# A change to a kernel

A Trainium2 kernel in raw Bass. Each change is traced through the code before it is run; then its result is given, and at the end why.

## The inputs

From the reference program:

~~~python
D_MODEL = 1024
BATCH = 1
SEQ = 1024
DEPTH = 2
GRID_W = 64
CTX_LEN = 256
EPS = 1e-6
NEG_INF = -1e30
HEAD_DIM = 64
N_Q_HEADS = (D_MODEL // 2) // HEAD_DIM
N_KV_HEADS = N_Q_HEADS // 4
Q_GROUP = N_Q_HEADS // N_KV_HEADS
WINDOW = 128
BLOCK = 128
ROPE_BASE = 10000.0
ATT_WIDTH = N_Q_HEADS * HEAD_DIM
KV_WIDTH = N_KV_HEADS * HEAD_DIM
GM_WIDTH = D_MODEL // 2
GM_GROUPS = 8
GM_GROUP_DIM = GM_WIDTH // GM_GROUPS
CHUNK = 128
Q_END = ATT_WIDTH
KV_END = Q_END + 2 * KV_WIDTH
IN_WIDTH = KV_END + 2 * GM_WIDTH
MIX_WIDTH = ATT_WIDTH + GM_WIDTH
POOL_SIZES = (2, 4, 8, 16)
POOL_GROUPS = len(POOL_SIZES)
POOL_GROUP_DIM = D_MODEL // POOL_GROUPS
D_FF_DENSE = 256 * ((8 * D_MODEL // 3 + 255) // 256)
N_EXPERTS = 8
TOP_K = 2
D_FF_EXPERT = 7 * D_MODEL // 2
N_EVEN = (DEPTH + 1) // 2
N_ODD = DEPTH // 2
kernel_name = "hybrid_window_gmlp_pool_moe_dit"
_drawn_inputs = setup_inputs
def setup_inputs(seed: int = 0) -> dict:
    key = jax.random.key(seed)
    ks = jax.random.split(key, 24)
    D = D_MODEL
    f32 = jnp.float32
    nrm = lambda k, shp, s: jax.random.normal(k, shp, f32) * s
    return {
        "x": nrm(ks[0], (BATCH, SEQ, D), 1.0),
        "c": nrm(ks[1], (BATCH, D), 1.0),
        "ctx": nrm(ks[2], (BATCH, CTX_LEN, D), 1.0),
        "c_ctx": nrm(ks[3], (D,), 1.0),
        "w_ada": nrm(ks[4], (DEPTH, D, 6 * D), D ** -0.5),
        "b_ada": nrm(ks[5], (DEPTH, 6 * D), 0.02),
        "w_in": nrm(ks[6], (N_EVEN, D, IN_WIDTH), D ** -0.5),
        "attn_sink": nrm(ks[7], (N_EVEN, N_Q_HEADS), 1.0),
        "gm_gain": 1.0 + nrm(ks[8], (N_EVEN, GM_WIDTH), 0.1),
        "gm_w_s": nrm(ks[9], (N_EVEN, GM_GROUPS, CHUNK, CHUNK), CHUNK ** -0.5),
        "gm_b_s": 1.0 + nrm(ks[10], (N_EVEN, GM_GROUPS, CHUNK), 0.1),
        "w_out": nrm(ks[11], (N_EVEN, MIX_WIDTH, D), MIX_WIDTH ** -0.5),
        "ffn_w_gate": nrm(ks[12], (N_EVEN, D, D_FF_DENSE), D ** -0.5),
        "ffn_w_up": nrm(ks[13], (N_EVEN, D, D_FF_DENSE), D ** -0.5),
        "ffn_w_down": nrm(ks[14], (N_EVEN, D_FF_DENSE, D), D_FF_DENSE ** -0.5),
        "pool_w": nrm(ks[15], (N_ODD, POOL_GROUPS, POOL_GROUP_DIM, POOL_GROUP_DIM), POOL_GROUP_DIM ** -0.5),
        "pool_scale": 1.0 + nrm(ks[16], (N_ODD, D), 0.1),
        "router_w": nrm(ks[17], (N_ODD, D, N_EXPERTS), D ** -0.5),
        "moe_w_gate": nrm(ks[18], (N_ODD, N_EXPERTS, D, D_FF_EXPERT), D ** -0.5),
        "moe_w_up": nrm(ks[19], (N_ODD, N_EXPERTS, D, D_FF_EXPERT), D ** -0.5),
        "moe_w_down": nrm(ks[20], (N_ODD, N_EXPERTS, D_FF_EXPERT, D), D_FF_EXPERT ** -0.5),
        "final_gain": 1.0 + nrm(ks[21], (D,), 0.1),
    }
def setup_inputs(seed=0):
    import zlib
    import numpy as np
    out = dict(_drawn_inputs(seed))
    spreads = {}
    factors = {'attn_sink': 31.127}
    for name, (base, spread) in spreads.items():
        noise = np.random.default_rng([zlib.crc32(name.encode()), seed]).standard_normal(out[name].shape)
        drawn = base * np.exp(spread * noise) if base else spread * noise
        out[name] = __import__('jax').numpy.asarray(drawn.astype(out[name].dtype))
    for name, factor in factors.items():
        out[name] = (out[name] * factor).astype(out[name].dtype)
    return out
~~~

## The kernel

This version passes the check below. Parts that the changes do not touch are left out, as marked.

~~~python
from contextlib import ExitStack
import numpy as np
import concourse.bass as bass
from concourse import mybir
P = 128
D = 1024
SEQ = 1024
CTX_LEN = 256
DEPTH = 2
GRID_W = 64
EPS = 1e-6
NEG_INF = -1e30
HEAD = 64
Q_HEADS = D // 2 // HEAD
# ... lines 15 to 17 left out
GM_GROUPS = 8
WINDOW = 128
POOL_SIZES = (2, 4, 8, 16)
# ... lines 21 to 23 left out
N_EXPERTS = 8
TOP_K = 2
# ... lines 26 to 31 stand in the diff
CHUNK_FF = 256
FB = CHUNK_FF // P
TOKENS = 512
TILES_PASS = TOKENS // P
# ... lines 36 to 77 left out
    def sem(name):
        used.append(nc.alloc_semaphore(f"{phase}_{name}"))
        return used[-1]
    ctx.callback(clear)
    return sem
def modulation_phase(nc, mod, dram, keep, first_load):
    F, R = mybir.dt.float32, mybir.dt.float32r
    ACT, ALU = mybir.ActivationFunctionType, mybir.AluOpType
    ctx = ExitStack()
    with ctx:
        def sb(n, s, d=F):
            return ctx.enter_context(nc.sbuf_tensor(f"mod_{n}", s, d))
# ... lines 90 to 94 left out
        sem = phase_semaphores(nc, ctx, "mod")
# ... lines 96 to 105 left out
        eps = sb("eps", [P, 1])
        root = sb("root", [P, TX + TC])
        rstd = sb("rstd", [P, TX + TC])
# ... lines 109 to 141 left out
        def _(pe):
# ... lines 143 to 152 left out
            def columns(n):
# ... lines 154 to 180 left out
        def _(act):
# ... lines 182 to 184 left out
            for g, (first, tiles, _) in enumerate(GROUPS):
# ... lines 186 to 191 left out
                act.activation(root[:, first:first + tiles], sums[:, first:first + tiles], ACT.Sqrt, scale=1.0 / D,
                               bias=eps[:, 0:1]).then_inc(rooted, 1)
# ... lines 194 to 253 left out
def projection_phase(nc, w_in, w_ada, dram, keep):
    F, R = mybir.dt.float32, mybir.dt.float32r
    ACT, ALU = mybir.ActivationFunctionType, mybir.AluOpType
    ctx = ExitStack()
    with ctx:
        def sb(n, s, d=F):
            return ctx.enter_context(nc.sbuf_tensor(f"proj_{n}", s, d))
# ... lines 261 to 265 left out
        sem = phase_semaphores(nc, ctx, "proj")
        W = 256
        w_hi = [sb(f"w_hi{i}", [P, KD, W], R) for i in range(2)]
        def in_place(n, s):
            raw = nc.alloc_sbuf_tensor_at(f"proj_raw_{n}", s, F, offset=nc.sbuf_base)
            return sb(n, s, R), raw
# ... lines 272 to 285 left out
        summed, pick_ok, vec_mm, vec_out = (sem(n) for n in ("summed", "pick_ok", "vec_mm", "vec_out"))
# ... lines 287 to 496 left out
def attention_phase(nc, sink, w_ada, dram, keep):
    F, R = mybir.dt.float32, mybir.dt.float32r
    ACT, ALU, AX = mybir.ActivationFunctionType, mybir.AluOpType, mybir.AxisListType
    ctx = ExitStack()
    with ctx:
        def sb(n, s, d=F):
            return ctx.enter_context(nc.sbuf_tensor(f"att_{n}", s, d))
        def ps(n, s):
            return ctx.enter_context(nc.psum_tensor(f"att_{n}_ps", s, F))
        sem = phase_semaphores(nc, ctx, "att")
        CTX = TC * P
        GROUP = Q_HEADS // (KV_WIDTH // HEAD)
# ... lines 509 to 548 left out
        def _(pe):
            def score(s):
                n, h = STEPS[s]
                first, last, at = band(n)
                side = h // GROUP
# ... lines 554 to 577 left out
            def value(g, quarter):
                n, h = STEPS[g * GROUP]
                first, last, _ = band(n)
                side = h // (Q_HEADS // 2)
# ... lines 582 to 655 left out
        def _(act):
# ... lines 657 to 669 left out
            def copy_turned(s):
# ... lines 671 to 676 left out
                act.activation(prob_t[g % 2][:, 0:keys // P, h, :],
                               turn_ps[:, FAR:FAR + keys].rearrange("p (a q) -> p a q", q=P), ACT.Copy).then_inc(copied, 1)
# ... lines 679 to 685 left out
        def _(pool):
            for s, (n, h) in enumerate(STEPS):
                first, last, _ = band(n)
# ... lines 689 to 695 stand in the diff
    with ctx:
        def sb(n, s, d=F):
            return ctx.enter_context(nc.sbuf_tensor(f"mix_{n}", s, d))
        def ps(n, s):
            bank = ctx.enter_context(nc.psum_tensor(f"mix_{n}_ps", [P, 512], F))
# ... lines 701 to 703 left out
        sem = phase_semaphores(nc, ctx, "mix")
        GM = D // 2
        KB = 2
        BLOCKS = KD // KB
# ... lines 708 to 728 stand in the diff
        vec_ps, col_ps, gate_ps = y_ps[0], y_ps[2][:, 0:4 * VEC_ROWS].rearrange("p (j r) -> p j r", r=VEC_ROWS), (y_ps[3], y_ps[1])
        w_s_ld, gain_ld, vec_ld, bias_ld, x_ld = sem("w_s_ld"), sem("gain_ld"), sem("vec_ld"), sem("bias_ld"), [sem(f"x_ld{i}") for i in range(2)]
        w_ld, w_rounded, w_split = [sem(f"w_ld{b}") for b in range(BLOCKS)], sem("w_rounded"), sem("w_split")
        made, vec_mm, vec_ok, col_mm, gate_mm, gate_ok, mod_st = (
            sem(n) for n in ("made", "vec_mm", "vec_ok", "col_mm", "gate_mm", "gate_ok", "mod_st"))
        w_turned, w_copied, summed, rooted, rstd_ok, v_ok, mixed, gm_ok = (
            sem(n) for n in ("w_turned", "w_copied", "summed", "rooted", "rstd_ok", "v_ok", "mixed", "gm_ok"))
# ... lines 736 to 746 stand in the diff
        def _(sp):
            sp.dma_start(w_s[:, :, :], gm["w_s"].rearrange("a g t s -> t (a g) s")).then_inc(w_s_ld, 16)
            sp.dma_start(gain[:, :], gm["gain"][0, :].partition_broadcast(P)).then_inc(gain_ld, 16)
            blocks = gm["w_out"].rearrange("a (k p) f -> p (a k) f", p=P)
            for b in range(BLOCKS):
                k = slice(b * KB, (b + 1) * KB)
                sp.dma_start(w_raw[:, k, :], blocks[:, k, :]).then_inc(w_ld[b], 16)
                if b == 0:
                    at = 0
                    for layer, vectors in ((0, range(2, 6)), (1, range(6))):
                        rows = b_ada[layer, vectors[0] * D:(vectors[-1] + 1) * D].rearrange("(r d) -> r d", d=512)
# ... lines 758 to 773 stand in the diff
            pool.memset(first[:, :, :], 0.0).then_inc(made, 1)
            pool.wait_ge(made, 1)
            pool.memset(first[0:1, 0, :], 1.0)
# ... lines 777 to 789 stand in the diff
                for half in range(2):
                    row = 2 * i + half
                    pe.matmul(vec_ps[0:VEC_ROWS, :], keep["pick"][:, VEC_ROWS - 1 - row:2 * VEC_ROWS - 1 - row],
                              keep["mod_sum"][:, i - PROJ_VECTORS, half * 512:(half + 1) * 512],
                              start=(row == 2 * PROJ_VECTORS), stop=False)
            pe.matmul(vec_ps[0:VEC_ROWS, :], keep["ident"][0:VEC_ROWS, 0:VEC_ROWS], keep["vec_part"][:, :], start=False, stop=True)\
              .then_inc(vec_mm, 1)
# ... lines 797 to 803 left out
            for g in range(GM_GROUPS):
                if g >= 2:
                    pe.wait_ge(gm_ok, g - 1)
                pe.matmul(gm_ps[g % 2][:, :, :], w_s_t[:, g, :], keep["v_gm"][:, :, g * HEAD:(g + 1) * HEAD],
                          start=True, stop=True).then_inc(mixed, 1)
# ... lines 809 to 816 left out
            def turn(t):
                if t == 0:
                    pe.wait_ge(gm_ok, GM_GROUPS)
                if t >= 2:
                    pe.wait_ge(cat_split, 2 * (t - 1))
# ... lines 822 to 827 stand in the diff
                    pe.wait_ge(w_split, BLOCKS)
                    pe.wait_ge(gate_ok, 3)
# ... lines 830 to 835 stand in the diff
                        pe.matmul(bank[:, :], cat_hi[t % 2][:, k, :], w_hi[:, k, cols], start=(k == 0), stop=False)
                        pe.matmul(bank[:, :], cat_hi[t % 2][:, k, :], w_lo[:, k, cols], start=False, stop=False)
# ... lines 838 to 845 left out
        def _(act):
            act.wait_ge(summed, 2)
            act.activation(root[:, :], v_sum[:, :], ACT.Sqrt, scale=1.0 / GM, bias=eps[:, 0:1]).then_inc(rooted, 1)
            def round_w(b):
                k = slice(b * KB, (b + 1) * KB)
# ... lines 851 to 856 stand in the diff
            for b in range(1, BLOCKS):
                round_w(b)
            def round_cat(t):
                for half in range(2):
# ... lines 861 to 864 left out
                    act.activation(cat_hi[t % 2][:, 4 * half:4 * half + 4, :], by_feature(t, half), ACT.Copy)\
# ... lines 866 to 884 stand in the diff
            dve.memset(eps[:, :], EPS).then_inc(summed, 1)
            dve.tensor_tensor(v_sum[:, :], keep["v_sums"][:, :, 0], keep["v_sums"][:, :, 1], ALU.add).then_inc(summed, 1)
            dve.wait_ge(rooted, 1)
            dve.reciprocal(rstd[:, :], root[:, :]).then_inc(rstd_ok, 1)
# ... lines 889 to 891 left out
                dve.scalar_tensor_tensor(keep["v_gm"][:, t, :], keep["v_gm"][:, t, :], rstd[:, t:t + 1], gain[:, :],
                                         ALU.mult, ALU.mult).then_inc(v_ok, 1)
            def rest_w(b):
                k = slice(b * KB, (b + 1) * KB)
                dve.wait_ge(w_rounded, b + 1)
                dve.tensor_tensor(w_lo[:, k, :], w_raw[:, k, :], w_hi[:, k, :].bitcast(F), ALU.subtract).then_inc(w_split, 1)
            def vectors():
                dve.wait_ge(vec_mm, 1)
                dve.tensor_tensor(vec[:, :], vec_ps[0:VEC_ROWS, :], vec_bias[:, :], ALU.add).then_inc(vec_ok, 1)
# ... lines 901 to 937 left out
            for i, (layer, vector) in enumerate(REST_VECTORS):
                if vector >= 3:
                    cols = keep["ffn_cols"] if layer == 0 else keep["moe_cols"]
# ... lines 941 to 943 left out
            x.then_inc(gate_ok, 1)
# ... lines 945 to 953 stand in the diff
    F, R = mybir.dt.float32, mybir.dt.float32r
    ACT, ALU = mybir.ActivationFunctionType, mybir.AluOpType
    ctx = ExitStack()
    with ctx:
        def sb(n, s, d=F):
            return ctx.enter_context(nc.sbuf_tensor(f"pool_{n}", s, d))
# ... lines 960 to 964 left out
        sem = phase_semaphores(nc, ctx, "pool")
# ... lines 966 to 968 left out
        band, edge, weights, x_norm = (keep[n] for n in ("pool_band", "pool_edge", "pool_weights", "xn_rows"))
        shift, scale, gate, scales = (sb(n, [P, D]) for n in ("shift", "scale", "gate", "scales"))
# ... lines 971 to 979 left out
        gated = sb("gated", [P, D])
        sums, root, rstd = (sb(n, [P, 2 * TX]) for n in ("sums", "root", "rstd"))
        eps = sb("eps", [P, 1])
# ... lines 983 to 986 left out
        mod_ld, out_ld, x_st = (sem(n) for n in ("mod_ld", "out_ld", "x_st"))
# ... lines 988 to 1168 left out
def routing_phase(nc, router_w, dram, keep):
    F, I = mybir.dt.float32, mybir.dt.int32
    ACT, ALU, AX = mybir.ActivationFunctionType, mybir.AluOpType, mybir.AxisListType
    ctx = ExitStack()
    with ctx:
        def sb(n, s, d=F):
            return ctx.enter_context(nc.sbuf_tensor(f"route_{n}", s, d))
# ... lines 1176 to 1180 left out
        sem = phase_semaphores(nc, ctx, "route")
        E = N_EXPERTS
        router = sb("router", [P, KD, E])
        before = sb("before", [P, P])
        ones = sb("ones", [P, P])
        expert_of = sb("expert_of", [P, E])
# ... lines 1187 to 1282 left out
        def _(act):
            for i in range(2 * KD):
                k = i % KD
                act.wait_ge(turned, i + 1)
                act.activation(h[i][:, :], turn_ps[i % 3][:, :], ACT.Identity, scale=keep["moe_cols"][:, 0, k:k + 1],
                               bias=keep["moe_cols"][:, 1, k:k + 1]).then_inc(h_ok, 1)
# ... lines 1289 to 1387 left out
            dve.tensor_copy(keep["table"][:, :, :], table_f[0:1, :, :])
# ... lines 1389 to 1392 left out
def output_phase(nc, final_gain, dram, keep, out):
    F, I = mybir.dt.float32, mybir.dt.int32
    ACT, ALU = mybir.ActivationFunctionType, mybir.AluOpType
    ctx = ExitStack()
    with ctx:
        def sb(n, s, d=F):
            return ctx.enter_context(nc.sbuf_tensor(f"out_{n}", s, d))
        sem = phase_semaphores(nc, ctx, "out")
        EARLY = keep["out_early"].shape[1]
        N = TX + TILES_PASS
# ... lines 1403 to 1405 left out
        sums, root, rstd = (sb(n, [P, N]) for n in ("sums", "root", "rstd"))
        eps, warm = sb("eps", [P, 1]), sb("warm", [P, 1])
        ld, eps_ok, squared, rooted, ready, done = (sem(n) for n in ("ld", "eps_ok", "squared", "rooted", "ready", "done"))
        x_ld = keep["early_ld"] + [sem(f"x_ld{t}") for t in range(EARLY, TX)]
        stored, summed, written = sem("stored"), sem("summed"), sem("written")
# ... lines 1411 to 1440 left out
        def _(act):
            act.wait_ge(eps_ok, 1)
            act.activation(warm[:, :], eps[:, :], ACT.Sqrt)
            for t in range(N):
# ... lines 1445 to 1449 left out
                act.activation(root[:, t:t + 1], sums[:, t:t + 1], ACT.Sqrt, scale=1.0 / D, bias=eps[:, 0:1]).then_inc(rooted, 1)
        @block.vector
        def _(dve):
            dve.memset(eps[:, :], EPS).then_inc(eps_ok, 1)
            dve.wait_ge(ld, 16)
            for t in range(N):
                dve.wait_ge(rooted, t + 1)
# ... lines 1457 to 1463 stand in the diff
    gate_w, up_w, down_w = weights
    ctx = ExitStack()
    with ctx:
        def sb(n, s, d=F):
            return ctx.enter_context(nc.sbuf_tensor(f"{name}_{n}", s, d))
        def ps(n):
            return ctx.enter_context(nc.psum_tensor(f"{name}_{n}", [P, TOKENS], F))
        def in_place(n, s):
# ... lines 1472 to 1487 stand in the diff
        y_t = sb("y_t", [P, KD, TOKENS])
        if y_out is None:
            y_out = sb("y_out", [P, TILES_PASS, D])
# ... lines 1491 to 1494 left out
        g_loaded, u_loaded, d_loaded = ([sem(f"{n}_ld{i}") for i in range(2)] for n in "gud")
        x_loaded, all_stored = (sem(n) for n in ("x_ld", "all_st"))
        aside_ld = sem("aside_ld") if aside else None
# ... lines 1498 to 1500 left out
        x_turned, x_rounded, x_whole, x_split = (sem(n) for n in ("x_t", "x_rnd", "x_wh", "x_spl"))
# ... lines 1502 to 1507 stand in the diff
            return table is not None and width == P
        S0 = 0 if table is None else 16
        FETCHED = 0 if table is None else 1
        def wait_stored(eng, p, t):
            if table is not None or p:
                eng.wait_ge(y_stored[t], p * 16 + S0)
        weighed = sem("weighed") if table is not None else None
        scattered = sem("scattered") if table is not None else None
# ... lines 1516 to 1585 left out
        def _(sp):
            def pick(w, expert, lo_row, rows, lo_col, cols):
# ... lines 1588 to 1590 left out
            def load_in(p, c, par, expert):
                n = p * C + c
                sp.wait_ge(u_done, (n - 1) * FB + U0)
                sp.dma_start(raw_g[par][:, :, :], pick(gate_w, expert, 0, D, c * CHUNK_FF, CHUNK_FF)
                             .rearrange("(k p) f -> p k f", p=P)).then_inc(g_loaded[par], 16)
                sp.dma_start(raw_u[par][:, :, :], pick(up_w, expert, 0, D, c * CHUNK_FF, CHUNK_FF)
                             .rearrange("(k p) f -> p k f", p=P)).then_inc(u_loaded[par], 16)
# ... lines 1598 to 1601 left out
            def expert_of(p):
                if table is None:
                    return 0
                return sp.value_load(table[0:1, 0, bass.ds(p, 1)], min_val=0, max_val=gate_w.shape[0] - 1)
            def one_pass(p):
                expert = expert_of(p)
                def step(c, par):
                    load_in(p, c, par, expert)
                    load_down(p, c - 1, 1 - par, expert)
                chunk_pairs(sp, p, 1, C - 1, step)
# ... lines 1612 to 1618 stand in the diff
            pool.sem_inc(x_turned, X0)
            def fetch(p):
                pool.wait_ge(x_turned, p * KD + X0)
                for t in range(TILES_PASS):
                    rows_of(pool, p, t, x_rows[:, t, :]).then_inc(x_loaded, 16)
            def add_result(p):
                for t in range(TILES_PASS):
# ... lines 1626 to 1628 left out
                    pool.dma_start(y_rows(p, t), y_out[:, t, :], accum_op=ALU.add).then_inc(done[t], 16)
# ... lines 1630 to 1663 left out
            if table is not None:
                fetch(0)
                pool.memset(y_out[:, :, :], 0.0).then_inc(scattered, 1)
                pool.wait_ge(scattered, 1)
# ... lines 1668 to 1673 stand in the diff
                    follows = pool.value_load(table[0:1, 1, bass.ds(p + 1, 1)], min_val=0, max_val=len(WIDTHS))
                    with pool.If(follows > 0):
# ... lines 1676 to 1678 left out
            if aside:
                pool.wait_ge(aside_ld, 16 * len(aside))
        @block.tensor
        def _(pe):
            pe.sem_inc(u_done, U0)
            pe.sem_inc(y_done, Y0)
            def turn_rows(p, k):
                if k == 0:
                    if table is not None or p:
                        pe.wait_ge(x_loaded, (p + FETCHED) * TILES_PASS * 16)
                    pe.wait_ge(silu_done, p * C * FB + H0)
                    pe.wait_ge(h_whole, p * C * FB + H0)
                if k >= 4:
                    pe.wait_ge(x_whole, p * KD + k - 3)
                for t in range(TILES_PASS):
                    last = pe.transpose(x_ps[k % 4][:, t * P:(t + 1) * P], x_rows[:, t, k * P:(k + 1) * P],
                                        ident[:, :])
                last.then_inc(x_turned, 1)
# ... lines 1697 to 1753 left out
            def hidden_few(p, c, par):
                n = p * C + c
                early = type(c) is int and c < 2
# ... lines 1757 to 1798 left out
            def pass_of_few(p):
# ... lines 1800 to 1809 left out
                pe.sem_inc(y_turned, KD)
                return leaving
            def one_pass(p, width, narrow):
# ... lines 1813 to 1818 left out
                chunk_pairs(pe, p, 1, C - 1, step)
                leaving = pe.mark_branch_hint_location() if table is not None else None
# ... lines 1821 to 1828 stand in the diff
            act.sem_inc(silu_done, H0)
            act.sem_inc(y_left, O0)
            def round_up(n, par, raw, hi, loaded, rounded, freed, count):
                act.wait_ge(freed, count)
                act.wait_ge(loaded[par], (n - par) * 8 + 16)
                act.activation(hi[par][:, :, :], raw[par][:, :, :], ACT.Copy).then_inc(rounded, 1)
# ... lines 1835 to 1858 left out
            def ready_tokens(p):
                act.wait_ge(u_done, p * C * FB + U0)
                act.wait_ge(h_split, p * C * FB + H0)
                for k in range(KD):
                    act.wait_ge(x_turned, p * KD + k + 1 + X0)
                    act.wait_ge(x_split, p * KD + k - 1 + 2)
                    act.activation(x_full[:, k % 2, :], x_ps[k % 4][:, :], ACT.Identity,
                                   scale=columns[:, 0, k:k + 1], bias=columns[:, 1, k:k + 1]).then_inc(x_whole, 1)
                    act.wait_ge(x_whole, p * KD + k + 1)
                    act.activation(x[:, k, 0, :], x_full[:, k % 2, :], ACT.Copy).then_inc(x_rounded, 1)
# ... lines 1869 to 1894 left out
            def one_pass(p, width, narrow):
# ... lines 1896 to 1915 left out
                for t in range(TILES_PASS):
                    if t < tiles:
                        act.wait_ge(y_turned, p * KD + 2 * t + 1 + T0)
                        wait_stored(act, p, t)
                        if table is not None:
                            act.wait_ge(weighed, p + 1)
                        act.activation(y_out[:, t, 0:D // 2], y_ps[2 * t % 4][:, :], ACT.Copy, scale=weight_at(t))\
# ... lines 1923 to 1929 stand in the diff
                ready_tokens(0)
            each_width(act, "act", one_pass)
            ran = passes if table is None else act.value_load(table[0:1, 0, 15:16], min_val=1, max_val=passes)
            for t in range(TILES_PASS):
                act.wait_ge(y_stored[t], ran * 16 + S0 - 16 if table is not None else (passes - 1) * 16)
            act.sem_inc(all_stored, 1)
        @block.vector
        def _(dve):
# ... lines 1938 to 1940 left out
            else:
                dve.sem_inc(y_added, A0)
            dve.sem_inc(g_split, W0)
            dve.sem_inc(u_split, W0)
# ... lines 1945 to 1995 left out
            def split_tokens(p, k):
                dve.wait_ge(x_rounded, p * KD + k + 1)
                dve.tensor_tensor(x[:, k, 1, :], x_full[:, k % 2, :], x[:, k, 0, :].bitcast(F),
                                  ALU.subtract).then_inc(x_split, 1)
            def whole_few(p, c, par):
                n = p * C + c
                dve.wait_ge(silu_done, (n + 1) * FB + H0)
                gated = h_full[:, par, 0:CHUNK_FF]
# ... lines 2004 to 2033 left out
            def one_pass(p, width, narrow):
# ... lines 2035 to 2039 left out
                def step(c, par, share=2, rest_next=True):
# ... lines 2041 to 2054 left out
                    else:
                        rest_hidden(p, c, par, 0, width)
# ... lines 2057 to 2062 stand in the diff
                    rest_hidden(p, c, par, 1, width)
                    if share:
# ... lines 2065 to 2083 left out
                else:
                    dve.wait_ge(y_added, (p + 1) * C * KD + A0)
                    dve.sem_inc(y_whole, 1)
                tiles = -(-width // P)
                for t in range(tiles):
                    dve.wait_ge(y_turned, p * KD + 2 * t + 2 + T0)
                    wait_stored(dve, p, t)
                    if table is not None:
                        dve.wait_ge(weighed, p + 1)
                    dve.tensor_scalar(y_out[:, t, D // 2:D], y_ps[(2 * t + 1) % 4][:, :], weight_at(t), None, ALU.mult)\
                       .then_inc(y_right, TILES_PASS - tiles + 1 if t == tiles - 1 else 1)
                return leaving
# ... lines 2096 to 2104 stand in the diff
def backbone(nc, a, tables, out):
    F, R, I = mybir.dt.float32, mybir.dt.float32r, mybir.dt.int32
    dram = dict(tables)
    for name, shape, dtype in (("pool_mod", [4, D], F), ("x2", [SEQ, D], F), ("x3", [SEQ + TOKENS, D], F),
                               ("xn", [SEQ + TOKENS, D], F)):
        dram[name] = nc.dram_tensor(f"scratch_{name}", shape, dtype).ap()
    outer = ExitStack()
    with outer:
        outer.enter_context(nc.allow_non_contiguous_dma(reason="small vectors and tables, one number to a partition"))
        def sb(stack, n, s, d=F):
            return stack.enter_context(nc.sbuf_tensor(n, s, d))
        keep = {
            "ident": sb(outer, "ident", [P, P]),
            "ffn_cols": sb(outer, "ffn_cols", [P, 3, KD]),
# ... lines 2119 to 2124 left out
            "token_now": sb(outer, "token_now", [P, TILES_PASS], I),
            "tokens": sb(outer, "tokens", [P, TX], I),
            "table": sb(outer, "table", [1, 2, MAX_PASSES_PAD], I),
        }
# ... lines 2129 to 2134 stand in the diff
            keep["c_silu"] = left.enter_context(nc.sbuf_tensor("c_silu", [P, 2, KD], F))
            with right:
                with tokens_side:
                    for name in ("x_hi", "x_lo"):
                        keep[name] = tokens_side.enter_context(nc.sbuf_tensor(name, [P, KD, SEQ + CTX_LEN], R))
                    keep["w_first_raw"] = nc.alloc_sbuf_tensor_at("w_first_raw", [P, KD, CHUNK_FF], F, offset=nc.sbuf_base)
                    keep["w_first_lo"] = tokens_side.enter_context(nc.sbuf_tensor("w_first_lo", [P, KD, CHUNK_FF], R))
                    keep["first_ld"] = outer.enter_context(nc.semaphore("first_ld"))
                    def first_load(sp):
# ... lines 2144 to 2151 stand in the diff
                        keep[f"{name}_at"] = nc.sbuf_top
                    projection_phase(nc, a["w_in"], a["w_ada"], dram, keep)
# ... lines 2154 to 2165 stand in the diff
            return pool.dma_start(to, dram["xn"][(p * TILES_PASS + t) * P:(p * TILES_PASS + t + 1) * P, :])
        groups = len(POOL_SIZES)
        pooling, wide = ExitStack(), D // groups
        with pooling:
            keep["dense_rows"] = sb(pooling, "dense_rows", [P, TILES_PASS, D])
            keep["dense_stored"] = [pooling.enter_context(nc.semaphore(f"dense_stored{t}")) for t in range(TILES_PASS)]
# ... lines 2172 to 2177 left out
            tables_aside = (
                (keep["pool_band"][:, :, :, :], dram["band"].rearrange("g e s t -> s g e t")),
                (keep["pool_edge"][:, :, :, :], dram["edge"].rearrange("g e s t -> s g e t")),
                (keep["pool_weights"][:, :, :, :], a["pool_w"].rearrange("a g (c p) d -> p (a g) c d", p=P)),
                *((dram["xn"][SEQ + i * P:SEQ + (i + 1) * P, :].rearrange("p (k q) -> p k q", q=P),
# ... lines 2183 to 2189 stand in the diff
            routing_phase(nc, a["router_w"], dram, keep)
        def slot_tile(pool, p, t, to):
# ... lines 2192 to 2194 left out
            pool.sem_inc(gathered, 1)
# ... lines 2196 to 2234 left out
        return nc.dram_tensor(name, a.shape, mybir.dt.from_np(a.dtype), kind="ExternalInput").ap()
    for name in _INS:
        aps[name] = declare(f"in_{name}", np.ascontiguousarray(inputs[name]))
    for name, table in constants().items():
# ... lines 2239 to 2243 left out
~~~

## The check

Each version is built for the chip and then run in the instruction-level simulator with its race detector on. The run must end, and the outputs must be finite and agree with the reference within bounds. A version can fail by a data race, a semaphore race, a deadlock, NaN or inf, wrong values, a read of memory that it has not written, or a refusal by the build. The simulator fills memory that was never written with NaN and refuses most reads of bytes that still belong to an earlier tile.

## Change 1, to the kernel above

~~~diff
--- before.py
+++ after.py
@@ -26,6 +26,7 @@
 REST_VECTORS = [(0, v) for v in range(2, 6)] + [(1, v) for v in range(6)]
 PROJ_VECTORS = 5
 VEC_ROWS = 2 * len(REST_VECTORS)
+FFN_X_FROM = 80 * 1024
 KD = D // P
 TX = SEQ // P
 TC = CTX_LEN // P
@@ -689,7 +690,7 @@
                 row = prob[s % PROBS][:, 0:last - first + CTX]
                 pool.wait_ge(inverse_ok, s + 1)
                 pool.tensor_scalar(row, row, inverse[s % 3][:, 0:1], None, ALU.mult).then_inc(scaled, 1)
-def mixer_output_phase(nc, b_ada, gm, dram, keep):
+def mixer_output_phase(nc, b_ada, gm, ffn_w, dram, keep):
     F, R = mybir.dt.float32, mybir.dt.float32r
     ACT, ALU = mybir.ActivationFunctionType, mybir.AluOpType
     ctx = ExitStack()
@@ -708,21 +709,24 @@
         w_hi = sb("w_hi", [P, KD, D], R)
         w_raw = nc.alloc_sbuf_tensor_at("mix_w_raw", [P, KD, D], F, offset=nc.sbuf_base)
         w_lo = sb("w_lo", [P, KD, D], R)
-        first = sb("first", [VEC_ROWS, 2, P])
+        first = ctx.enter_context(nc.sbuf_tensor("mix_first", [VEC_ROWS, 2, P], F, side="right"))
         vec_bias = sb("vec_bias", [VEC_ROWS, 512])
         vec = sb("vec", [VEC_ROWS, 512])
+        gated = nc.alloc_sbuf_tensor_at("mix_gated", [P, D], F, offset=nc.sbuf_base)
         w_s = sb("w_s", [P, GM_GROUPS, P])
-        w_s_t = sb("w_s_t", [P, GM_GROUPS, P])
-        bias = sb("bias", [P, GM_GROUPS])
+        w_s_t = nc.alloc_sbuf_tensor_at("mix_w_s_t", [P, GM_GROUPS, P], F, offset=keep["x_first_at"] + TILES_PASS * D * 4)
         gain = sb("gain", [P, GM])
-        eps = sb("eps", [P, 1])
-        v_sum, root, rstd = sb("v_sum", [P, TX]), sb("root", [P, TX]), sb("rstd", [P, TX])
+        bias, eps, v_sum, root, rstd, ssum, sroot, srstd = (
+            ctx.enter_context(nc.sbuf_tensor(f"mix_{n}", [P, w], F, side="right"))
+            for n, w in (("bias", GM_GROUPS), ("eps", 1), ("v_sum", TX), ("root", TX), ("rstd", TX), ("ssum", TX),
+                         ("sroot", TX), ("srstd", TX)))
         cat_hi = [sb(f"cat_hi{i}", [P, KD, P], R) for i in range(2)]
         cat_lo = [sb(f"cat_lo{i}", [P, KD, P], R) for i in range(2)]
-        gated = sb("gated", [P, D])
-        x_new = [sb(f"x_new{i}", [P, D]) for i in range(2)]
-        x_norm = [keep["x_first"][:, t, :] for t in range(TILES_PASS)] + [sb(f"x_norm{i}", [P, D])[:, :] for i in range(2)] * 2
-        ssum, sroot, srstd = (sb(n, [P, TX]) for n in ("ssum", "sroot", "srstd"))
+        x_new, x_late = ([nc.alloc_sbuf_tensor_at(f"mix_{n}{i}", [P, D], F, offset=keep["v_gm_at"] + (2 * j + i) * D * 4)
+                          for i in range(2)] for j, n in enumerate(("x_new", "x_norm")))
+        x_norm = [keep["x_first"][:, t, :] for t in range(TILES_PASS)] + [x_late[i][:, :] for i in range(2)] * 2
+        TOKENS_AT = {4: ((), (0,)), 5: ((1,), (2, 3)), 6: ((4, 5), (6, 7))}
+        ffn_x, ffn_x_raw, ffn_cols = keep["ffn_x"], keep["ffn_x_raw"], keep["ffn_cols"]
         gm_ps = [ps(f"gm{i}", [P, TX, HEAD]) for i in range(2)]
         turn_ps = [ps(f"turn{i}", [P, 4, P]) for i in range(2)]
         y_ps = [ps(f"y{i}", [P, 512]) for i in range(4)]
@@ -736,11 +740,14 @@
         turned, cat_rounded, cat_split, y_mm, y_read, x_ok, squared, s_root, s_rstd, x_normed = (
             sem(n) for n in ("turned", "cat_rounded", "cat_split", "y_mm", "y_read", "x_ok", "squared", "s_root",
                              "s_rstd", "x_normed"))
-        x_st = [sem(f"x_st{i}") for i in range(2)]
+        x_st = keep["x_st"]
+        tok_turned, tok_whole, tok_rounded, tok_split = (sem(n) for n in ("tok_turned", "tok_whole", "tok_rounded", "tok_split"))
+        tok_ps = [b.rearrange("p t h -> p (t h)") for b in gm_ps]
         def stores(t):
             return 16 * sum(1 if i < TILES_PASS else 2 for i in range(t % 2, t + 1, 2))
         def by_feature(t, half):
             return keep["att"][:, :, t * P:(t + 1) * P] if half == 0 else turn_ps[t % 2][:, :, :]
+        assert nc.sbuf_base <= keep["ffn_x_at"] and keep["ffn_x_at"] + KD * 2 * (TOKENS + CHUNK_FF) * 4 <= nc.sbuf_top
         block = ctx.enter_context(nc.Block())
         x_tiles = gm["x"].rearrange("a (t p) d -> (a t) p d", p=P)
         @block.sync
@@ -758,16 +765,27 @@
                         sp.dma_start(vec_bias[at:at + 2 * len(vectors), :], rows).then_inc(vec_ld, 16)
                         at += 2 * len(vectors)
                     sp.dma_start(bias[:, :], gm["b_s"].rearrange("a g t -> t (a g)")).then_inc(bias_ld, 16)
+            def store(t):
+                sp.wait_ge(x_normed, t + 1)
+                sp.dma_start(dram["x2"][t * P:(t + 1) * P, :], x_new[t % 2][:, :]).then_inc(x_st[t % 2], 16)
+                if t >= TILES_PASS:
+                    sp.dma_start(dram["xn"][t * P:(t + 1) * P, :], x_norm[t]).then_inc(x_st[t % 2], 16)
+            sp.wait_ge(mixed, GM_GROUPS)
             for t in range(TX):
                 if t >= 2:
+                    store(t - 2)
                     sp.wait_ge(x_st[t % 2], stores(t - 2))
-                    sp.wait_ge(x_normed, t - 1)
                 sp.dma_start(x_new[t % 2][:, :], x_tiles[t]).then_inc(x_ld[t % 2], 16)
                 if t == 1:
+                    for side, w in enumerate(ffn_w):
+                        sp.dma_start(keep["ffn_first_raw"][:, :, side, :],
+                                     w[0, 0:D, 0:CHUNK_FF].rearrange("(k p) f -> p k f", p=P)).then_inc(keep["ffn_first_ld"], 16)
                     sp.wait_ge(vec_ok, 1)
                     halves = dram["pool_mod"].rearrange("v (h d) -> (v h) d", h=2)
                     sp.dma_start(halves[0:6, :], vec[8:14, :]).then_inc(mod_st, 16)
                     sp.dma_start(halves[6:8, :], vec[18:20, :]).then_inc(mod_st, 16)
+            for t in range(TX - 2, TX):
+                store(t)
             sp.wait_ge(mod_st, 32)
         @block.gpsimd
         def _(pool):
@@ -777,13 +795,6 @@
             pool.memset(first[0:2, 1, :], 1.0).then_inc(made, 1)
             pool.wait_ge(made, 2)
             pool.memset(first[0:1, 1, :], 0.0).then_inc(made, 1)
-            for t in range(TX):
-                pool.wait_ge(x_normed, t + 1)
-                pool.dma_start(dram["x2"][t * P:(t + 1) * P, :], x_new[t % 2][:, :]).then_inc(x_st[t % 2], 16)
-                if t >= TILES_PASS:
-                    pool.dma_start(dram["xn"][t * P:(t + 1) * P, :], x_norm[t]).then_inc(x_st[t % 2], 16)
-            for i in range(2):
-                pool.wait_ge(x_st[i], stores(TX - 2 + i))
         @block.tensor
         def _(pe):
             for i in range(PROJ_VECTORS, len(REST_VECTORS)):
@@ -822,6 +833,15 @@
                 for j in range(4):
                     x = pe.transpose(turn_ps[t % 2][:, j, :], keep["u"][:, t, j * P:(j + 1) * P], keep["ident"][:, :])
                 x.then_inc(turned, 1)
+            def turn_tokens(k):
+                if k == 0:
+                    pe.wait_ge(x_normed, TILES_PASS)
+                if k >= 2:
+                    pe.wait_ge(tok_whole, k - 1)
+                for t in range(TILES_PASS):
+                    x = pe.transpose(tok_ps[k % 2][:, t * P:(t + 1) * P], keep["x_first"][:, t, k * P:(k + 1) * P],
+                                     keep["ident"][:, :])
+                x.then_inc(tok_turned, 1)
             def project(t):
                 pe.wait_ge(cat_split, 2 * t + 2)
                 if t == 0:
@@ -830,6 +850,9 @@
                 if t >= 2:
                     pe.wait_ge(y_read, t - 1)
                 for half in range(2):
+                    if t in TOKENS_AT:
+                        for k in TOKENS_AT[t][half]:
+                            turn_tokens(k)
                     bank = y_ps[2 * (t % 2) + half]
                     cols = slice(half * 512, (half + 1) * 512)
                     for k in range(KD):
@@ -851,6 +874,7 @@
                 act.wait_ge(w_ld[b], 16)
                 act.activation(w_hi[:, k, :], w_raw[:, k, :], ACT.Copy).then_inc(w_rounded, 1)
             round_w(0)
+            act.wait_ge(vec_mm, 1)
             for i in range(2):
                 act.wait_ge(w_turned, i + 1)
                 act.activation(w_s_t[:, 4 * i:4 * i + 4, :], turn_ps[i][:, :, :], ACT.Copy).then_inc(w_copied, 1)
@@ -866,19 +890,28 @@
                        .then_inc(cat_rounded, 1)
             def norm(t):
                 act.wait_ge(x_ok, t + 1)
-                if t < TILES_PASS:
-                    act.wait_ge(vec_mm, 1)
-                elif t >= TILES_PASS + 2:
+                if t >= TILES_PASS + 2:
                     act.wait_ge(x_st[t % 2], stores(t - 2))
                 act.activation(x_norm[t], x_new[t % 2][:, :], ACT.Square, accum_out=ssum[:, t:t + 1]).then_inc(squared, 1)
                 act.wait_ge(squared, t + 1)
                 act.activation(sroot[:, t:t + 1], ssum[:, t:t + 1], ACT.Sqrt, scale=1.0 / D, bias=eps[:, 0:1]).then_inc(s_root, 1)
                 act.wait_ge(s_rstd, t + 1)
                 act.activation(x_norm[t], x_new[t % 2][:, :], ACT.Copy, scale=srstd[:, t:t + 1]).then_inc(x_normed, 1)
+            def ready_tokens(k):
+                if k == 0:
+                    act.wait_ge(gate_ok, 1)
+                act.wait_ge(tok_turned, k + 1)
+                act.activation(ffn_x_raw[:, k, 1, :], tok_ps[k % 2][:, :], ACT.Identity, scale=ffn_cols[:, 0, k:k + 1],
+                               bias=ffn_cols[:, 1, k:k + 1]).then_inc(tok_whole, 1)
+                act.wait_ge(tok_whole, k + 1)
+                act.activation(ffn_x[:, k, 0, :], ffn_x_raw[:, k, 1, :], ACT.Copy).then_inc(tok_rounded, 1)
             round_cat(0)
             for t in range(TX):
                 if t + 1 < TX:
                     round_cat(t + 1)
+                for ks in TOKENS_AT.get(t, ()):
+                    for k in ks:
+                        ready_tokens(k)
                 norm(t)
         @block.vector
         def _(dve):
@@ -945,9 +978,16 @@
             for half in range(2):
                 dve.wait_ge(gate_mm, half + 1)
                 dve.tensor_copy(keep["gate0"][:, half * 512:(half + 1) * 512], gate_ps[half][:, :]).then_inc(gate_ok, 1)
+            def split_tokens(k):
+                dve.wait_ge(tok_rounded, k + 1)
+                dve.tensor_tensor(ffn_x[:, k, 1, :], ffn_x_raw[:, k, 1, :], ffn_x[:, k, 0, :].bitcast(F), ALU.subtract)\
+                   .then_inc(tok_split, 1)
             for t in range(TX):
                 if t + 1 < TX:
                     rest_cat(t + 1)
+                for ks in TOKENS_AT.get(t, ()):
+                    for k in ks:
+                        split_tokens(k)
                 add(t)
                 norm(t)
 def pool_phase(nc, pool_scale, ident, dram, keep):
@@ -1457,7 +1497,7 @@
                 dve.reciprocal(rstd[:, t:t + 1], root[:, t:t + 1]).then_inc(ready, 1)
                 dve.wait_ge(ready, t + 1)
                 dve.scalar_tensor_tensor(x[t], x[t], rstd[:, t:t + 1], gain[:, :], ALU.mult, ALU.mult).then_inc(done, 1)
-def expert_mlp_phase(nc, name, shape, weights, columns, ident, rows_of, y_rows, table, aside=None, gate_row=None, results=None, y_out=None, last_stored=None, x_rows=None):
+def expert_mlp_phase(nc, name, shape, weights, columns, ident, rows_of, y_rows, table, aside=None, gate_row=None, results=None, y_out=None, last_stored=None, x_rows=None, early=None):
     F, R = mybir.dt.float32, mybir.dt.float32r
     ACT, ALU, AX = mybir.ActivationFunctionType, mybir.AluOpType, mybir.AxisListType
     passes, C = shape
@@ -1472,16 +1512,21 @@
             raw = nc.alloc_sbuf_tensor_at(f"{name}_raw_{n}", s, F, offset=nc.sbuf_base)
             return sb(n, s, R), raw
         sem = phase_semaphores(nc, ctx, name)
+        if x_rows is None:
+            x_rows = sb("x_rows", [P, TILES_PASS, D])
         gu_hi = [sb(f"gu_hi{i}", [P, KD, 2, CHUNK_FF], R) for i in range(2)]
-        gu_lo, raw_gu = zip(*(in_place(f"gu_lo{i}", [P, KD, 2, CHUNK_FF]) for i in range(2)))
+        second = in_place("gu_lo1", [P, KD, 2, CHUNK_FF])
+        d_hi = [sb(f"d_hi{i}", [P, FB, D], R) for i in range(2)]
+        d_lo, raw_d = zip(*(in_place(f"d_lo{i}", [P, FB, D]) for i in range(2)))
+        if early is not None:
+            assert nc.sbuf_base == early["ffn_x_at"], (nc.sbuf_base, early["ffn_x_at"])
+        x = sb("x", [P, KD, 2, TOKENS], R)
+        gu_lo, raw_gu = zip(in_place("gu_lo0", [P, KD, 2, CHUNK_FF]), second)
+        if early is not None:
+            x, raw_gu = early["ffn_x"], (early["ffn_first_raw"], raw_gu[1])
         g_hi, u_hi = ([w[:, :, side, :] for w in gu_hi] for side in range(2))
         g_lo, u_lo = ([w[:, :, side, :] for w in gu_lo] for side in range(2))
         raw_g, raw_u = ([w[:, :, side, :] for w in raw_gu] for side in range(2))
-        d_hi = [sb(f"d_hi{i}", [P, FB, D], R) for i in range(2)]
-        d_lo, raw_d = zip(*(in_place(f"d_lo{i}", [P, FB, D]) for i in range(2)))
-        if x_rows is None:
-            x_rows = sb("x_rows", [P, TILES_PASS, D])
-        x = sb("x", [P, KD, 2, TOKENS], R)
         h_full = sb("h_full", [P, FB, TOKENS])
         x_full = h_full
         h = [sb(f"h{i}", [P, FB, 2, TOKENS], R) for i in range(2)]
@@ -1502,6 +1547,7 @@
         g_done, u_done, silu_done, h_whole, h_rounded, h_split = (sem(n) for n in ("g_mm", "u_mm", "silu", "h_wh", "h_rnd", "h_spl"))
         halves_added, y_whole = sem("halves"), sem("y_wh")
         y_done, y_added, y_turned, y_left, y_right = (sem(n) for n in ("y_mm", "y_add", "y_t2", "y_l", "y_r"))
+        X_STORED = 16 * (TX - TILES_PASS + TILES_PASS // 2) if early is not None else 0
         gate_loaded = sem("gate_ld") if table is not None else None
         gate_all = y_t[:, 0:2, :].rearrange("p a b -> p (a b)")
         def few(width):
@@ -1612,7 +1658,12 @@
                 if has_next(p):
                     load_in(p + 1, 0, parity(p + 1, 0), expert_of(p + 1))
                 load_down(p, C - 1, parity(p, C - 1), expert)
-            load_in(0, 0, 0, expert_of(0))
+            if early is None:
+                load_in(0, 0, 0, expert_of(0))
+            else:
+                sp.wait_ge(early["ffn_first_ld"], 32)
+                sp.sem_inc(g_loaded[0], 16)
+                sp.sem_inc(u_loaded[0], 16)
             each_pass(sp, one_pass)
         @block.gpsimd
         def _(pool):
@@ -1668,6 +1719,8 @@
                 for t, rows in enumerate(results.spare_rows):
                     pool.dma_start(rows, y_out[:, t, :]).then_inc(y_stored[t], 16)
             if table is None:
+                for stored in early["x_st"]:
+                    pool.wait_ge(stored, X_STORED)
                 each_pass(pool, one_pass)
             else:
                 with pool.Fori(0, passes - 1) as p:
@@ -1821,8 +1874,11 @@
                 down(p, C - 1, parity(p, C - 1), width, narrow, has_next(p))
                 turn_result(p, width, narrow)
                 return leaving
-            for k in range(KD):
-                turn_rows(0, k)
+            if early is None:
+                for k in range(KD):
+                    turn_rows(0, k)
+            else:
+                pe.sem_inc(x_turned, KD)
             each_width(pe, "pe", one_pass)
         @block.scalar
         def _(act):
@@ -1923,7 +1979,8 @@
                            .then_inc(y_left, TILES_PASS - tiles + 1 if t == tiles - 1 else 1)
                 return leaving
             if table is None:
-                ready_tokens(0)
+                act.sem_inc(x_whole, KD)
+                act.sem_inc(x_rounded, KD)
             round_g(0, 0, 0)
             round_u(0, 0, 0)
             if table is not None:
@@ -2057,6 +2114,9 @@
                     whole(p, c, 1, width, narrow)
                     if share == 1:
                         dve.wait_ge(y_turned, p * KD + T0)
+                        if early is not None and p == 0:
+                            for stored in early["x_st"]:
+                                dve.wait_ge(stored, X_STORED)
                     if share:
                         for db in range(2):
                             add(p, c - 1, db, cols, share == 1)
@@ -2096,9 +2156,11 @@
             if table is not None:
                 rest_g(0, 0, 0)
                 rest_u(0, 0, 0)
-            for k in range(KD):
-                split_tokens(0, k)
-            if table is None:
+            if table is not None:
+                for k in range(KD):
+                    split_tokens(0, k)
+            else:
+                dve.sem_inc(x_split, KD)
                 rest_g(0, 0, 0)
                 rest_u(0, 0, 0)
             each_width(dve, "dve", one_pass)
@@ -2129,6 +2191,8 @@
         picked = outer.enter_context(nc.semaphore("picked"))
         gathered = outer.enter_context(nc.semaphore("gathered"))
         named = outer.enter_context(nc.semaphore("named"))
+        keep["x_st"] = [outer.enter_context(nc.semaphore(f"x_st{i}")) for i in range(2)]
+        keep["ffn_first_ld"] = outer.enter_context(nc.semaphore("ffn_first_ld"))
         right, right_short, left, tokens_side = ExitStack(), ExitStack(), ExitStack(), ExitStack()
         with left:
             keep["attn_cols"] = left.enter_context(nc.sbuf_tensor("attn_cols", [P, 4, KD], F))
@@ -2144,8 +2208,10 @@
                         piece = a["w_in"].rearrange("a (k p) f -> p (a k) f", p=P)[:, :, KV_END:KV_END + CHUNK_FF]
                         sp.dma_start(keep["w_first_raw"][:, :, :], piece).then_inc(keep["first_ld"], 16)
                     modulation_phase(nc, a, dram, keep, first_load)
-                    for name, shape in (("pick", [P, 2 * VEC_ROWS - 1]), ("vec_part", [VEC_ROWS, 512]), ("u", [P, TX, D // 2]), ("v_gm", [P, TX, D // 2]), ("v_sums", [P, TX, 2])):
+                    for name, shape in (("v_gm", [P, TX, D // 2]), ("u", [P, TX, D // 2]), ("v_sums", [P, TX, 2]),
+                                        ("pick", [P, 2 * VEC_ROWS - 1]), ("vec_part", [VEC_ROWS, 512])):
                         keep[name] = right.enter_context(nc.sbuf_tensor(name, shape, F, side="right"))
+                        keep[f"{name}_at"] = nc.sbuf_top
                     for name, shape, dtype in (("q_parts", [P, Q_HEADS, SEQ], R), ("k_parts", [P, 4, SEQ + CTX_LEN], R),
                                                ("v", [P, TX + TC, KV_WIDTH], F)):
                         keep[name] = right_short.enter_context(nc.sbuf_tensor(name, shape, dtype, side="right"))
@@ -2154,12 +2220,19 @@
                 keep["gate0"] = left.enter_context(nc.sbuf_tensor("gate0", [P, D], F))
                 keep["att"] = left.enter_context(nc.sbuf_tensor("att", [P, Q_HEADS // 2, SEQ], F))
                 x_first_at = nc.sbuf_base
+                keep["x_first_at"] = x_first_at
                 keep["x_first"] = nc.alloc_sbuf_tensor_at("x_first", [P, TILES_PASS, D], F, offset=x_first_at)
+                pool_tables = len(POOL_SIZES) * (3 * P + D // len(POOL_SIZES) // P * (D // len(POOL_SIZES))) * 4
+                keep["ffn_x_at"] = x_first_at + TILES_PASS * D * 4 + pool_tables + FFN_X_FROM
+                keep["ffn_x"] = nc.alloc_sbuf_tensor_at("ffn_x_early", [P, KD, 2, TOKENS], R, offset=keep["ffn_x_at"])
+                keep["ffn_x_raw"] = nc.alloc_sbuf_tensor_at("ffn_x_raw", [P, KD, 2, TOKENS], F, offset=keep["ffn_x_at"])
+                keep["ffn_first_raw"] = nc.alloc_sbuf_tensor_at("ffn_first_raw", [P, KD, 2, CHUNK_FF], F,
+                                                                offset=keep["ffn_x_at"] + KD * 2 * TOKENS * 4)
                 with nc.sbuf_tensor("mod_sum", [P, len(REST_VECTORS) - PROJ_VECTORS, D], F) as keep["mod_sum"]:
                     with right_short:
                         attention_phase(nc, a["attn_sink"], a["w_ada"], dram, keep)
                     mixer_output_phase(nc, a["b_ada"], {"x": a["x"], "w_s": a["gm_w_s"], "b_s": a["gm_b_s"], "gain": a["gm_gain"],
-                                                        "w_out": a["w_out"]}, dram, keep)
+                                                        "w_out": a["w_out"]}, (a["ffn_w_gate"], a["ffn_w_up"]), dram, keep)
         def tile_rows(y):
             return lambda p, t: y[bass.ds((p * TILES_PASS + t) * P, P), :]
         def token_tile(pool, p, t, to):
@@ -2183,7 +2256,7 @@
                    keep["ident"][:, :].unsqueeze(1).to_broadcast([P, KD, P])) for i in range(TILES_PASS)))
             expert_mlp_phase(nc, "ffn", (SEQ // TOKENS, FF_DENSE // CHUNK_FF), (a["ffn_w_gate"], a["ffn_w_up"], a["ffn_w_down"]),
                              keep["ffn_cols"], keep["ident"], token_tile, tile_rows(dram["x2"]), None, tables_aside,
-                             y_out=keep["dense_rows"], last_stored=keep["dense_stored"], x_rows=keep["x_first"])
+                             y_out=keep["dense_rows"], last_stored=keep["dense_stored"], x_rows=keep["x_first"], early=keep)
             keep["pool_h_hi"] = nc.alloc_sbuf_tensor_at("pool_h_hi", [P, TX, D], R, offset=nc.sbuf_base)
             keep["xn_rows"] = sb(pooling, "xn_rows", [P, TX, D])
             pool_phase(nc, a["pool_scale"], keep["ident"], dram, keep)
~~~

### Trace

1. Hunks, in order.
   - Constant `FFN_X_FROM` = 80 KiB; `ffn_w` argument.
   - Mixer SBUF: `first` and the small vectors go to the right side. `gated` lies over `w_s`, `w_s_t` at `x_first_at`+16 KiB, and `x_new`/`x_late` over `v_gm`. Adds `TOKENS_AT` and the `ffn_x` names.
   - `x_st` becomes an outer semaphore; adds four `tok_*` semaphores, `tok_ps` over the gm banks and an assert.
   - Stores move from gpsimd to sync; two FFN weight loads are added.
   - PE `turn_tokens`, ACT `ready_tokens`, DVE `split_tokens`. `act.wait_ge(vec_mm, 1)` moves forward.
   - Expert phase: new buffer order, `early`, `X_STORED`, `sem_inc` in place of the first pass's token work, `x_st` waits on gpsimd and DVE.
   - Backbone: right-side order, addresses, `early=keep`.

2. Mixer space, offsets from `x_first_at`. `mod_sum` takes 5·4096 = 20480. Then `w_hi` 32768, `w_lo` 32768, `vec_bias` 2048, `vec` 2048, `w_s` 4096, `gain` 2048, `cat_hi` 8192, `cat_lo` 8192. The sum is 112640. `ffn_x_at` is 16384 + 4·(384+512)·4 + 81920 = 16384 + 14336 + 81920 = 112640. The first half of the assert holds with equality.

3. Second half. `KD * 2 * (TOKENS + CHUNK_FF) * 4` = 49152, so the end is 161792. The right side holds 16384 + 16384 + 64 + 156 + 2048 + 1024 + 228 = 36288, about 36.4 KB padded. Can both fit? The FFN's own buffers are `gu_hi` 32 KiB, `gu_lo` 32, `d_hi` 16, `d_lo` 16, `x` 32, `h_full` 4, `h` 16, `y_t` 16 = 164 KiB. They start 30 KiB above `x_first_at` if the new equality assert holds, so they end at 198656. 161792 + 36400 = 198192, which is below that. If the FFN fits, the mixer does. The FFN total is unchanged by the reordering.

4. FFN base assert. From the phase base: `gu_hi` 32 KiB, `gu_lo1` 16, both `d_hi` 16, both `d_lo` 16 = 80 KiB = `FFN_X_FROM`. The phase base must be `x_first_at` + 16 KiB + 14 KiB. The lines that allocate the pool tables are left out; the formula matches three P-wide band tables and one [2, 256] weight per group. `x` is 32 KiB, then `gu_lo0`, so `ffn_first_raw` at +32 KiB is exactly `raw_gu[0]`. `zip(in_place(...), second)` yields (lo0, lo1), (raw0, raw1) correctly.

5. `w_s_t` at +16384..20480 is the last row of `mod_sum`, and `x_first` is the first four. PE reads `mod_sum` for `vec_ps`, ending in `vec_mm`. ACT's first write there comes after `act.wait_ge(vec_mm, 1)`, and every `norm` is later on ACT. The removed wait in `norm` is therefore covered.

6. `gated` over `w_s`: DVE writes it when tile 0's projection result is consumed. The PE transposes of `w_s` precede the mixing matmuls (`w_copied` guards `w_s_t`), and matmuls complete in program order per the Trainium skill's TensorE page. No open read of `w_s` remains.

7. `x_new` over `v_gm`: `v_gm` is 16 KiB, and offsets 0, 4, 8, 12 KiB fill it exactly. Its last readers are the eight mixing matmuls; `sp.wait_ge(mixed, GM_GROUPS)` precedes the first x load. `x_late[0]` is first written by ACT at t=4 after `x_ok` 5, which descends from those loads. Nothing `mixed` needs is queued on sync after this wait: the w_s, gain, bias and w_out loads are above it.

8. Sync loop. t=0, 1: loads. t=2: `store(0)` waits `x_normed` 1, then `x_st[0]` ≥ 16, then reload. t=6: `store(4)` issues two stores; wait `stores(4)` = 16·(1+1+2) = 64, which is everything issued on it. After the loop `store(6)`, `store(7)` bring each to 96. ACT `norm(6)` waits the same 64 before rewriting `x_late[0]`. `X_STORED` = 16·(8−4+2) = 96, the full total.

9. PE/ACT/DVE cycle? The PE loop order of `turn` and `project` is left out; `turn(t)` waits `cat_split` 2(t−1), which suits `turn(t+1)` ahead of `project(t)`. With that:
   - t=4, second half: `turn_tokens(0)` needs `x_normed` 4, i.e. ACT `norm(3)`, from projection 3. Satisfied.
   - ACT t=4: `round_cat(5)`, `ready_tokens(0)`, `norm(4)`. DVE: `rest_cat(5)`, `split_tokens(0)`, `add(4)`. PE then finishes half 1, so `add(4)` runs.
   - t=5: k=1 has no wait; k=2 needs `tok_whole` 1, k=3 needs 2. ACT reaches `ready_tokens(1)` after `norm(4)` and `round_cat(6)`, neither needing projection 5.
   - t=6: k=4, 5 need 3, 4 (ACT t=5). k=6, 7 need 5, 6, made by ACT at t=6 after `norm(5)`, which needs only projection 5.
   No cycle. Were `turn(t+1)` behind `project(t)`, `round_cat(6)` would close one; the printed order on ACT and DVE speaks against that.

10. PSUM: do tokens collide with the gm result? PE passed `pe.wait_ge(gm_ok, GM_GROUPS)` in `turn(0)`. Reuse of bank k%2 waits `tok_whole` k−1, the reader of k−2. The second ACT copy reads SBUF only. The transposes stand before a bank's k=0 matmul, in other banks, so no open group is disturbed.

11. `ready_tokens`: `gate_ok` 1 is attached to DVE's last column write, so `ffn_cols` is ready. The raw value goes in slot 1; `tok_whole` k+1 guards the ACT copy; `tok_rounded` guards DVE, which subtracts onto exactly the same bytes. Eight k values are written, all of `ffn_x`. Operands are SBUF/PSUM for ACT and SBUF for DVE, legal.

12. FFN entry. `ffn_first_ld` gets 2·16; sync waits 32, the full count, then raises `g_loaded[0]` and `u_loaded[0]` to 16, the n=0 threshold. `x_turned`, `x_whole`, `x_rounded`, `x_split` each get KD, as the dropped loops gave, so pass 1's thresholds (`p * KD + ...`) keep their values. `x_loaded` for p=1 is 64 with `FETCHED` 0, unchanged.

13. Stores may still be reading `v_gm` bytes when the FFN starts. Those bytes begin at least 178 KiB above `x_first_at`; `h` ends at 178 KiB, so only `y_t` can overlap. DVE waits both 96s before the first `add(..., share == 1)`. gpsimd waits 96 before fetching `xn` and accumulating into `x2`. A write of `y_t` by another engine before that is not printed.

14. MoE call: `early` is None. Every `early[...]` use is under `table is None` or `early is not None`. The buffer total is the same.

15. Forecast. The riskiest access is `y_t` over outstanding stores, closed by `dve.wait_ge(stored, X_STORED)`. Next come the exact-equality layout and the PE loop order, both partly unseen. The printed counts and addresses agree to the byte, and no fault is found, so a pass is expected.

Verdict before the run: it passes the check (chance of passing: 77 in 100).

### Result

The version passed the check. It also gave the right result on a Trainium2 chip.

## Why change 1 passed

A near version read memory that it had not written, or went out of bounds:

~~~text
RuntimeError: Attempt to read data for sbuf tensor ffn_raw_gu_lo0_6204 (id: 139) accessed memory that's potentially conflicting with
  - ffn_first_raw_2933 (line 2227, 
~~~

From that version to this one:

~~~diff
--- before.py
+++ after.py
@@ -1523,4 +1523,6 @@
         x = sb("x", [P, KD, 2, TOKENS], R)
         gu_lo, raw_gu = zip(in_place("gu_lo0", [P, KD, 2, CHUNK_FF]), second)
+        if early is not None:
+            x, raw_gu = early["ffn_x"], (early["ffn_first_raw"], raw_gu[1])
         g_hi, u_hi = ([w[:, :, side, :] for w in gu_hi] for side in range(2))
         g_lo, u_lo = ([w[:, :, side, :] for w in gu_lo] for side in range(2))
~~~

The simulator accepts the reads of the early data because the FFN reads it through the handles that wrote it. `ffn_first_raw` is filled in the mixer. The FFN's own raw handle for `gu_lo0` lies on the same bytes: `ffn_x_at` plus `KD * 2 * TOKENS * 4` = 32768, just behind `x`. The line `x, raw_gu = early["ffn_x"], (early["ffn_first_raw"], raw_gu[1])` rebinds both. `raw_g[0]` and `raw_u[0]` are derived below it, so `round_g(0, 0, 0)` and `round_u(0, 0, 0)` read `ffn_first_raw`. PE likewise reads `ffn_x`, which ACT and DVE filled.

The near version lacks just these two lines. Its addresses are equal, but the read goes through `ffn_raw_gu_lo0`, and the message names `ffn_first_raw` as the conflicting owner. Which instruction read is not printed; likely ACT's first rounding. The rule comes from the check: most reads under another name of bytes that still belong to an earlier tile are refused. The same would apply to `x` against `ffn_x_early` (not run). On a chip equal bytes would likely give equal values (not run).

Placement rests on `assert nc.sbuf_base == early["ffn_x_at"]`: 80 KiB of weight buffers equals `FFN_X_FROM`.

The trace in hindsight. The forecast was right. Step 4 came nearest to the deciding point: it showed that `ffn_first_raw` is "exactly `raw_gu[0]`" in address. It did not ask under which name the bytes are read, nor quote the rebinding, which is what the near version's run tests; step 15 put `y_t` and the stores first instead. The recounts agree: 112640, 161792, 36288, 198656, 64 and 96. Step 4 rested on unprinted pool table allocations, step 9 on the unprinted PE loop order, and step 13 on unprinted `y_t` writers. The pass settles the first two for the build and the simulator: the equality assert held and no cycle exists. It also shows no race detected on `y_t`.

To carry over. When a phase fills a later phase's buffer early through a fixed-address tensor, check beyond address equality that every first read uses the handle that was written, and that derived views are taken after the rebinding.
